# A change to a kernel

A Trainium2 kernel in raw Bass. Each change is traced through the code before it is run; then its result is given, and at the end why.

## The inputs

From the reference program:

~~~python
D_MODEL = 2048
BATCH = 1
SEQ = 256
DEPTH = 1
N_MEM = 256
MLA_HEADS = 16
QK_NOPE_DIM = 128
QK_ROPE_DIM = 64
V_HEAD_DIM = 128
KV_LORA_RANK = 512
QK_HEAD_DIM = QK_NOPE_DIM + QK_ROPE_DIM
SOFTMAX_SCALE = QK_HEAD_DIM ** -0.5
ROPE_THETA = 10000.0
Q_BLOCK = 128
LRU_WIDTH = D_MODEL
LRU_BLOCKS = 16
LRU_BLOCK_DIM = LRU_WIDTH // LRU_BLOCKS
LRU_CONV_WIDTH = 4
LRU_C = 8.0
X_HEADS = 4
X_HEAD_DIM = 128
D_FF = 5632
FFN_CONV_WIDTH = 3
EPS = 1e-6
Q_COLS = MLA_HEADS * QK_HEAD_DIM
IN_SIZES = (Q_COLS, KV_LORA_RANK, QK_ROPE_DIM, LRU_WIDTH, LRU_WIDTH, D_MODEL, D_MODEL)
IN_COLS = sum(IN_SIZES)
IN_SPLIT_IDX = tuple(int(v) for v in np.cumsum(IN_SIZES)[:-1])
kernel_name = "hybrid_mla_rglru_gated_merge_layer"
~~~

The reference program's inputs, by name, type and shape:

~~~text
x: float32 [1, 256, 2048]
mem: float32 [1, 256, 2048]
positions: int32 [1, 256]
g_pre_mix: float32 [1, 2048]
g_post_mix: float32 [1, 2048]
w_in: float32 [1, 2048, 11840]
g_ckv: float32 [1, 512]
w_ukv: float32 [1, 512, 4096]
w_o_mla: float32 [1, 2048, 2048]
w_conv_lru: float32 [1, 4, 2048]
b_conv_lru: float32 [1, 2048]
w_rg: float32 [1, 16, 128, 128]
b_rg: float32 [1, 16, 128]
w_ig: float32 [1, 16, 128, 128]
b_ig: float32 [1, 16, 128]
lru_lambda: float32 [1, 2048]
w_o_lru: float32 [1, 2048, 2048]
w_out: float32 [1, 2048, 2048]
g_pre_x: float32 [1, 2048]
g_post_x: float32 [1, 2048]
g_mem: float32 [1, 2048]
w_cq: float32 [1, 2048, 512]
w_ck: float32 [1, 2048, 512]
w_cv: float32 [1, 2048, 512]
w_co: float32 [1, 512, 2048]
g_pre_ffn: float32 [1, 2048]
g_post_ffn: float32 [1, 2048]
w_up: float32 [1, 2048, 11264]
w_fconv: float32 [1, 3, 11264]
b_fconv: float32 [1, 11264]
w_down: float32 [1, 5632, 2048]
~~~

## The kernel

This version passes the check below. Parts that the changes do not touch are left out, as marked.

~~~python
from contextlib import ExitStack
import concourse.bass as bass
from concourse import mybir
F32 = mybir.dt.float32
F32R = mybir.dt.float32r
I32 = mybir.dt.int32
ALU = mybir.AluOpType
ACT = mybir.ActivationFunctionType
AX = mybir.AxisListType.X
P = 128
D = 2048
T = 256
KT = D // P
# ... lines 14 to 21 left out
EPS = 1e-6
SLOTS = 4
LEAD = 2
OFF_CKV = HEADS * QH
OFF_LX = OFF_CKV + RANK + ROPE
OFF_LY = OFF_LX + D
OFF_GM = OFF_LY + D
OFF_GL = OFF_GM + D
X_BANKS = [5, 6, 7, 1, 2]
# ... lines 31 to 37 stand in the diff
SCALE = QH ** -0.5
TERMS = [(0, 0), (1, 0), (0, 1)]
XSCALE = 128 ** -0.5
Q_ORDER = [1, 2, 0]
NEG = -1e30
G_PRE_MIX, G_POST_MIX, G_PRE_X, G_POST_X, G_MEM, G_PRE_FFN, G_POST_FFN, B_CONV = range(0, 128, 16)
W_CONV, B_RG, B_IG, LAM, G_CKV = 128, 192, 208, 224, 240
W_F, B_F = 256, 640
class Phase:
    def __init__(self, after, trips, ends, crosses=True):
        self.trips, self.ends, self.n = trips, ends, len(ends)
# ... lines 49 to 73 left out
class Tally:
    def __init__(self, eng, sem):
        self.eng, self.sem, self.n, self.off = eng, sem, 0, 0
    def mark(self, ins):
        ins.then_inc(self.sem, 1)
        self.n += 1
        return ins
    def now(self):
        return self.off + self.n
    def wait(self):
        self.eng.wait_ge(self.sem, self.now())
    def link(self, ins):
        self.mark(ins)
        self.wait()
# ... lines 88 to 94 left out
PH_OL = Phase(PH_LRU, 4, [0, 0, 0, 2] * 2, crosses=False)
# ... lines 96 to 98 left out
PH_CV = Phase(PH_CQ, 1, [0, 2, 0, 2])
PH_CO = Phase(PH_CV, 1, [0] * 4)
PH_UP, PH_DN, _last = [], [], PH_CO
# ... lines 102 to 106 left out
def build(nc, a, out):
# ... lines 108 to 117 left out
    with ExitStack() as ctx:
        def sb(name, shape, dt=F32):
            return ctx.enter_context(nc.sbuf_tensor(name, shape, dt))
        def sem(name):
            return ctx.enter_context(nc.semaphore(name))
# ... lines 123 to 125 left out
        asp = sb("asp", [P, KT, 2 * T], F32R)
        big_a = sb("big_a", [P, KT, T])
        big_b = sb("big_b", [P, KT, T])
        scr = sb("scr", [P, 4096])
        cr = sb("cr", [P, 4, T])
        par = sb("par", [P, 6 * P])
        ident = sb("ident", [P, P])
        ones = sb("ones", [P, P])
# ... lines 134 to 138 left out
        nst = sb("nst", [P, 4, 20])
        ps = ctx.enter_context(nc.psum_tensor("ps", [P, 8, 512], F32))
        def s(c, n=1):
            return scr[:, c * T:(c + n) * T]
        a_tok = big_a[:, :, :].rearrange("p (m k) t -> p m (k t)", m=2)
        b_tok = big_b[:, :, :].rearrange("p (m k) t -> p m (k t)", m=2)
# ... lines 145 to 147 left out
        yg = scr[:, :].rearrange("p (m d) -> p m d", m=2)
        PROW = scr[:, 0:6 * P].rearrange("p (t c) -> p t c", c=P)
        GROW = scr[:, 6 * P:7 * P]
        ckv_tok = scr[:, 0:4 * T].rearrange("p (m d) -> p m d", m=2)
# ... lines 152 to 154 left out
        PR = [scr[:, 384 * e:384 * e + 384] for e in range(2)]
        PT = [scr[:, 2048 + 384 * e:2048 + 384 * e + 384] for e in range(2)]
        QRAW, QROPE, ROTT = s(11), s(12), s(13)
        QN = [s(14), s(15)]
        VC = scr[:, 768:1280].rearrange("p (m e d) -> p m e d", m=2, e=2)
        KC = [cur[:, e * T:(e + 1) * T] for e in range(2)]
        GW = cur[:, :].rearrange("p (g e j) -> p g e j", g=2, e=2)
        XR, XC, RG, IG = ([s(n), s(n + 1)] for n in (0, 2, 4, 6))
        TH, SQT, RC, YY = ([s(n), s(n + 1)] for n in (8, 10, 12, 14))
        OLG = [s(0, 2), s(2, 2)]
        CVT = scr[:, 0:4 * T].rearrange("p (m d) -> p m d", m=2)
        CKT = [s(12 + j) for j in range(4)]
        RR = s(11)
# ... lines 168 to 173 stand in the diff
        HID = [s(12), s(13)]
        landed = [sem(f"landed{n}") for n in range(SLOTS)]
        hi_done, lo_done, gemm_step = sem("hi_done"), sem("lo_done"), sem("gemm_step")
        cross_done, tile_out = sem("cross_done"), sem("tile_out")
        dve_self, pool_self = sem("dve_self"), sem("pool_self")
        x_in = [sem(f"x_in{n}") for n in range(8)]
        par_in, pos_in, gate_w_in, mem_in, x2_in = (
            sem(n) for n in ("par_in", "pos_in", "gate_w_in", "mem_in", "x2_in"))
        out_stored = sem("out_stored")
        consts_made, prow_zero, mask_made = sem("consts_made"), sem("prow_zero"), sem("mask_made")
        lam_exp, kv_cur = sem("lam_exp"), sem("kv_cur")
        g_in0, g_turned, g_ready = sem("g_in0"), sem("g_turned"), sem("g_ready")
        par_turned, par_ready = sem("par_turned"), sem("par_ready")
        x_sq, x_scaled, x_turned, x_hi, x_lo = (sem(n) for n in ("x_sq", "x_scaled", "x_turned", "x_hi", "x_lo"))
        ckv_mm, ckv_sq, ckv_out, ckv_scaled, ckv_turned, ckv_hi, ckv_lo = (
            sem(n) for n in ("ckv_mm", "ckv_sq", "ckv_out", "ckv_scaled", "ckv_turned", "ckv_hi", "ckv_lo"))
        var_ready, root_ready = sem("var_ready"), sem("root_ready")
        angle_ready, table_ready = sem("angle_ready"), sem("table_ready")
        rot_done, roped = sem("rot_done"), sem("roped")
        scores_done, neg_max, exps_done, sums_inv, probs_ready, probs_turned, probs_copied, pv_done, o_hi, o_lo = (
            sem(n) for n in ("scores_done", "neg_max", "exps_done", "sums_inv", "probs_ready", "probs_turned",
                             "probs_copied", "pv_done", "o_hi", "o_lo"))
        conv_done, gates_mm, gates_act, lru_t, lru_root, lru_a, lru_scan, y_act, hrg, hrg_hi, hrg_lo = (
            sem(n) for n in ("conv_done", "gates_mm", "gates_act", "lru_t", "lru_root", "lru_a", "lru_scan",
                             "y_act", "hrg", "hrg_hi", "hrg_lo"))
        lru_rc = sem("lru_rc")
        merged_out, m_turned, m_hi, m_lo = sem("merged_out"), sem("m_turned"), sem("m_hi"), sem("m_lo")
        mem_sq, mem_scaled, mem_turned, mem_hi, mem_lo = (
            sem(n) for n in ("mem_sq", "mem_scaled", "mem_turned", "mem_hi", "mem_lo"))
        rms_ready = sem("rms_ready")
        g_mix_in, wo_mm, wo_sq, wo_gain = (sem(n) for n in ("g_mix_in", "wo_mm", "wo_sq", "wo_gain"))
# ... lines 205 to 212 stand in the diff
        fin_sq, fin_out = sem("fin_sq"), sem("fin_out")
        def wo_ready(eng, n):
            if n % 4 == 3:
                eng.wait_ge(gemm_step, PH_WO.g0 + 8 * (n // 4 + 1))
            else:
                eng.wait_ge(wo_mm, 3 * (n // 4) + n % 4 + 1)
        def co_ready(eng, n):
            if n == 7:
                eng.wait_ge(gemm_step, PH_CO.g_end)
            else:
                eng.wait_ge(co_mm, n + 1)
        def wo_cols(n):
            return n // 2 % 2, slice((n // 4) * 1024 + (n % 2) * 512, (n // 4) * 1024 + (n % 2 + 1) * 512)
        def quarter(b):
            return slice(b * 512, (b + 1) * 512)
        def load_x(eng, m):
            for b in range(4):
                eng.dma_start(a_tok[:, m, quarter(b)], x_tok[:, m, quarter(b)]).then_inc(x_in[4 * m + b], 16)
        def load_rows(eng, rows):
            eng.wait_ge(prow_zero, 1)
            for tile, at, name in rows:
                src = a[name]
                if name == "w_fconv":
                    for kk in range(3):
                        eng.dma_start(PROW[0:2 * FT, tile + kk, :], src[0, kk].rearrange("(r c) -> r c", c=P)).then_inc(par_in, 16)
                    continue
                if name == "w_conv_lru":
                    src = src[0].rearrange("k (r c) -> (k r) c", c=P)
                elif name in ("b_rg", "b_ig"):
                    src = src[0]
                else:
                    src = src[0].rearrange("(r c) -> r c", c=P)
                n = src.shape[0]
                eng.dma_start(PROW[at:at + n, tile, :], src).then_inc(par_in, 16)
        def xst(h, n):
            at = 64 + 8 * h + 2 * n
# ... lines 249 to 258 left out
        def rounds(eng, ph, body, first_apart=False, last_apart=False):
            first, n = int(first_apart), ph.trips - last_apart
            if first_apart:
                body(0)
            if n - first == 1:
                body(first)
            else:
                with eng.Fori(first, n) as i:
                    body(i)
            if last_apart:
                body(ph.trips - 1)
        @block.sync
        def _(sp):
# ... lines 272 to 349 left out
            sp.dma_start(g_row, a["g_post_ffn"].to_broadcast([P, D])).then_inc(g_in, 16)
            for m in range(2):
                for b in range(4):
                    sp.wait_ge(fin_out, 4 * m + b + 1)
                    cols = slice(b * 512, (b + 1) * 512)
                    sp.dma_start(out_tok[:, m, cols], out_sb[:, m, cols]).then_inc(out_stored, 16)
            sp.wait_ge(out_stored, 128)
        @block.tensor
        def _(pe):
# ... lines 359 to 371 left out
            def feature_tile(ph, i, c, j, bank, slot, lhs, k0, kn, src, first, last, note):
                for k in range(kn):
                    x = src[:, k0 + k, :]
                    f, l = first and k == 0, last and k == kn - 1
                    parts = [1, 0] if l and not f else [0, 1]
                    for n, part in enumerate(parts):
                        w = T if part else 2 * T
                        mm = pe.matmul(ps[:, bank, 0:w], lhs(part, k), x[:, 0:w], start=(f and part == 0),
# ... lines 380 to 382 left out
            def token_tile(ph, bank, m, rhs, k0, kn, src, first, last, note):
                for k in range(kn):
                    f, l = first and k == 0, last and k == kn - 1
                    parts = [1, 0] if l and not f else [0, 1]
                    for n, part in enumerate(parts):
                        x = src[:, k0 + k, part * T + m * P:part * T + m * P + P]
                        if part:
                            o, r = ps[:, bank, 0:T], rhs(k, False)
                        else:
                            o, r = ps[:, bank, :], rhs(k, True)
                        mm = pe.matmul(o, x, r, start=(f and part == 0), stop=(l and n == 1))
                if note:
# ... lines 395 to 405 stand in the diff
                        ready(8 * h + k)
                    f, l = h == 0 and k == 0, h == 1 and k == 7
                    feature_tile(ph, i, c, 2 * u + j, 2 * u + j, c, lambda part, _, k=k, j=j: wtile(c, part, 8, k, j * P),
                                 8 * h + k, 1, src, f, l, l or (h == 0 and j == 1 and k == 7))
            def wide_unit(ph, i, u, src, between=None, ready=None):
                for c in (2 * u, 2 * u + 1):
                    wide_piece(ph, i, c, src, ready, paced=ready is not None)
                    if between:
                        between(c)
            def rows_mm(bank, src, k, m, c, cols, first, last):
                for t, (part, low) in enumerate(TERMS):
                    mm = pe.matmul(ps[:, bank, :], src[:, k, low * T + m * P:low * T + (m + 1) * P], wsp[:, c, part, cols],
                                   start=(first and t == 0), stop=(last and t == 2))
                return mm
            def token_piece(ph, i, c, src, banks, back=4):
# ... lines 421 to 436 left out
            pe.transpose(ps[:, 4, 0:P], GROW, ident[:, :]).then_inc(g_turned, 1)
# ... lines 438 to 486 left out
            def turn_ckv():
# ... lines 488 to 490 left out
                for j in range(RT):
                    for m in range(2):
                        at = (j % 2) * T + m * P
# ... lines 494 to 613 left out
            for p in range(16):
# ... lines 615 to 619 left out
                pair = (2 * (p % 8), 2 * (p % 8) + 1)
                for m, k in [(m, k) for m in range(2) for k in pair] if p == 0 else [(m, k) for k in pair for m in range(2)]:
                    if p == 0 and k == 0:
                        pe.wait_ge(tile_out, PH_OL.t_end - 2 + 2 * m)
                    for b in range(2):
                        at = (k % 2) * 1024 + b * 512
# ... lines 626 to 648 left out
            for c in range(4):
                wide_piece(PH_CQ, 0, c, hsp, ready=lambda k: pe.wait_ge(x2_lo, k + 1))
# ... lines 651 to 671 left out
            for c in range(4):
                arrive(PH_CV, 0, c)
                u, h = c // 2, c % 2
                for m in range(2):
# ... lines 676 to 680 left out
                    for k in range(8):
                        f, l = h == 0 and k == 0, h == 1 and k == 7
                        token_tile(PH_CV, 2 * u + m, m, lambda _, two, k=k: rhs(k, two), 8 * h + k, 1, asp, f, l,
                                   l or (h == 0 and m == 1 and k == 7))
                if c == 0:
                    for h in range(XH):
                        x_scores(h)
                if c == 1:
                    for h in range(XH):
                        x_turn(h)
# ... lines 691 to 752 stand in the diff
                    pe.wait_ge(y_out, 8 * n)
                for k in range(fn - 4):
                    i, c = k // 4, k % 4
                    arrive(dn, i, c)
                    pe.wait_ge(hid_lo, f0 + k + 1)
                    for m in (1, 0):
                        if k == 0 and m == 0:
                            pe.wait_ge(tile_out, up.t_end)
# ... lines 761 to 763 left out
                i, last_ks = dn.trips - 1, range(fn - 4, fn)
# ... lines 765 to 784 left out
        def _(act):
            load_x(act, 1)
            def root(n, out_, in_, scale=1.0):
                act.wait_ge(var_ready, n)
                act.activation(out_, in_, ACT.Sqrt, scale=scale).then_inc(root_ready, 1)
            def hi(ph, i, c):
                p0 = ph.p0 + c
                if isinstance(i, int) and ph.p(i, c) >= PIECES:
                    return
                if c >= SLOTS and c - SLOTS < ph.n:
                    act.wait_ge(gemm_step, ph.g(i, ph.used[c - SLOTS]))
                elif not isinstance(i, int) or ph.g(i, 0) > 0:
                    act.wait_ge(gemm_step, ph.g(i, 0))
                act.wait_ge(landed[p0 % SLOTS], ph.landed(i, c))
                n = piece_size(ph, c)
                act.activation(wsp[:, p0 % SLOTS, 0, 0:n], raw[:, p0 % SLOTS, 0:n], ACT.Copy).then_inc(hi_done, 1)
            def cross(ph, i, j, slot=None, bank=None, scaled=None):
                slot = j % 4 if slot is None else slot
                bank = j % 4 if bank is None else bank
# ... lines 804 to 815 left out
            for b in range(4):
                for m in range(2):
                    act.wait_ge(x_in[4 * m + b], 16)
                    act.activation(b_tok[:, m, quarter(b)], a_tok[:, m, quarter(b)], ACT.Square,
                                   accum_out=nst[:, 3, 4 * m + b:4 * m + b + 1]).then_inc(x_sq, 1)
# ... lines 821 to 823 left out
            def x_high(ks):
                for k in ks:
                    act.wait_ge(x_turned, k - k % 2 + 2)
                    act.activation(hsp[:, k, 0:T], ps[:, X_BANKS[k // 2 % 5], (k % 2) * T:(k % 2 + 1) * T], ACT.Copy,
                                   scale=par[:, G_PRE_MIX + k:G_PRE_MIX + k + 1]).then_inc(x_hi, 1)
# ... lines 829 to 848 left out
            for j in range(RT):
                act.wait_ge(ckv_turned, j - j % 2 + 2)
                act.activation(asp[:, j, 0:T], ps[:, 5 + j // 2, (j % 2) * T:(j % 2 + 1) * T], ACT.Copy,
                               scale=par[:, G_CKV + j:G_CKV + j + 1]).then_inc(ckv_hi, 1)
# ... lines 853 to 869 left out
            def attention(u, ph, i, between):
# ... lines 871 to 875 left out
                for e in range(2):
                    act.wait_ge(neg_max, u * 2 + e + 1)
                    for q in range(2):
                        n = 2 * e + q
                        blk = PR[e][:, P * q:P * q + P * (q + 1)]
                        act.activation(blk, blk, ACT.Exp, bias=st[:, 12 + n:13 + n],
                                       accum_out=st[:, 16 + n:17 + n]).then_inc(exps_done, 1)
# ... lines 883 to 964 left out
            def o_lru(i):
                first, last = (isinstance(i, int) and i == n for n in (0, PH_OL.trips - 1))
# ... lines 967 to 981 left out
            def mem_high(ks):
                for k in ks:
                    act.wait_ge(mem_turned, k - k % 2 + 2)
                    act.activation(asp[:, k, 0:T], ps[:, 4 + (k // 2) % 4, (k % 2) * T:(k % 2 + 1) * T], ACT.Copy,
                                   scale=par[:, G_MEM + k:G_MEM + k + 1]).then_inc(mem_hi, 1)
            def square(out_, in_, norm, m, b):
                return act.activation(out_, in_, ACT.Square, accum_out=nst[:, norm, 4 * m + b:4 * m + b + 1])
# ... lines 989 to 1010 left out
            def x2_high(ks):
                for k in ks:
                    act.wait_ge(x2_turned, k - k % 2 + 2)
                    act.activation(hsp[:, k, 0:T], ps[:, 4 + (k // 2) % 4, (k % 2) * T:(k % 2 + 1) * T], ACT.Copy,
                                   scale=par[:, G_PRE_X + k:G_PRE_X + k + 1]).then_inc(x2_hi, 1)
            def x2_square(ns):
                for n in ns:
# ... lines 1018 to 1021 left out
                    square(junk[n % 2], a_tok[:, m, quarter(b)], 1, m, b).then_inc(x2_sq, 1)
            for c in range(4):
                hi(PH_CK, 0, c + LEAD)
                if c == 0:
# ... lines 1026 to 1028 left out
                    act.dma_start(g_res, a["g_post_x"].to_broadcast([P, D])).then_inc(g_x_in, 16)
# ... lines 1030 to 1045 left out
            def x_exps(h):
                act.wait_ge(neg_max, HEADS + h + 1)
                for q in range(2):
                    act.activation(XP[h][:, q, :], ps[:, 4 + h, q * T:(q + 1) * T], ACT.Exp,
                                   bias=xst(h, 1)[:, q:q + 1], scale=nst[:, 1, 16 + q:17 + q], accum_out=xst(h, 2)[:, q:q + 1]).then_inc(exps_done, 1)
            def x_copy(h):
                act.wait_ge(probs_turned, HEADS + h + 1)
                act.activation(XP[h], ps[:, 4 + h, :].rearrange("p (m t) -> p m t", m=2), ACT.Copy).then_inc(probs_copied, 1)
            def co_hi(h):
                act.wait_ge(pv_done, HEADS // 2 + h + 1)
                act.activation(hsp[:, h, 0:T], ps[:, 4 + h, 0:T], ACT.Copy).then_inc(o_hi, 1)
            for c in range(4):
                hi(PH_CV, 0, c + LEAD)
# ... lines 1059 to 1065 left out
                        x_copy(h)
            for h in range(2):
                co_hi(h)
            for e in range(2):
                cross(PH_CV, 0, 2 + e)
            hi(PH_CO, 0, 2)
# ... lines 1072 to 1084 stand in the diff
                    if 4 * m + b >= 2:
# ... lines 1086 to 1114 stand in the diff
                    pair(0)
# ... lines 1116 to 1125 stand in the diff
                    for e in range(2):
                        act.wait_ge(up_conv, i * 4 + 2 * f0 + e + 1)
# ... lines 1128 to 1134 stand in the diff
                        act.activation(hsp[:, bass.ds(i * 2 + e, 1), 0:T].rearrange("p a t -> p (a t)"), HID[e],
# ... lines 1136 to 1143 stand in the diff
                def dn_round(i):
                    for c in range(4):
                        hi(dn, i, c + LEAD)
                rounds(act, dn, dn_round, last_apart=(n == len(GROUPS) - 1))
            act.wait_ge(lo_done, PIECES)
            for m in range(2):
                for b in range(4):
                    act.wait_ge(y_out, 8 * (len(GROUPS) - 1) + 4 * m + b + 1)
                    act.activation(sq_junk[:, b * 512:(b + 1) * 512], y_tok[:, m, b * 512:(b + 1) * 512], ACT.Square,
                                   accum_out=st[:, 40 + 4 * m + b:41 + 4 * m + b]).then_inc(fin_sq, 1)
                root(9 + m, st[:, 4 + m:5 + m], st[:, 2 + m:3 + m])
        @block.vector
        def _(dve):
            own = Tally(dve, dve_self)
            def lo(ph, i, c):
                p0 = ph.p0 + c
                if isinstance(i, int) and ph.p(i, c) >= PIECES:
                    return
                dve.wait_ge(hi_done, ph.p(i, c) + 1)
                n, slot = piece_size(ph, c), p0 % SLOTS
                dve.tensor_tensor(wsp[:, slot, 1, 0:n], raw[:, slot, 0:n], wsp[:, slot, 0, 0:n].bitcast(F32),
                                  ALU.subtract).then_inc(lo_done, 1)
            def add(ph, i, j, dst, slot=None, bank=None):
                slot = j % 4 if slot is None else slot
                bank = j % 4 if bank is None else bank
# ... lines 1169 to 1172 left out
            def small_rms(n, src_sem, count):
                dve.wait_ge(src_sem, count)
                dve.tensor_scalar(st[:, 2:4], st[:, 0:2], 1.0 / D, EPS, ALU.mult, ALU.add).then_inc(var_ready, 1)
                dve.wait_ge(root_ready, n)
                newton(st[:, 2:4], st[:, 4:6], st[:, 6:8], st[:, 26:28])
            def newton(v, root_, r0, r):
                own.link(dve.reciprocal(r0, root_))
                own.link(dve.tensor_tensor(r, r0, r0, ALU.mult))
                own.link(dve.tensor_tensor(r, r, v, ALU.mult))
                own.link(dve.tensor_scalar(r, r, -0.5, 1.5, ALU.mult, ALU.add))
                ins = dve.tensor_tensor(r, r, r0, ALU.mult)
                ins.then_inc(rms_ready, 1)
                rms_n[0] += 1
                dve.wait_ge(rms_ready, rms_n[0])
            rms_n = [0]
            def tok_rms(n, norm, ms, sq_sem, count):
                v, root_, r0, r = (nst[:, norm, at + ms.start:at + ms.stop] for at in (8, 10, 12, 14))
                dve.wait_ge(sq_sem, count)
                own.link(dve.tensor_reduce(v, nst[:, norm, 0:8].rearrange("p (m b) -> p m b", m=2)[:, ms, :], AX, ALU.add))
                dve.tensor_scalar(v, v, 1.0 / D, EPS, ALU.mult, ALU.add).then_inc(var_ready, 1)
                dve.wait_ge(root_ready, n)
                newton(v, root_, r0, r)
# ... lines 1195 to 1231 left out
            for to in (0, 64):
                ins = dve.tensor_tensor(KRAW[to:to + 64, :], ps[64:P, 4, 0:T], cr[64:P, 3, :], ALU.add)
# ... lines 1234 to 1264 left out
            def q_out(ph, i):
# ... lines 1266 to 1268 left out
                for n, b in enumerate(Q_ORDER):
                    dve.wait_ge(cross_done, ph.x(i, n) + 1)
                    if b == 0:
                        ins = dve.tensor_tensor(QN[0], ps[:, b, 0:T], cr[:, n, :], ALU.add)
                    else:
                        for src, dst, to in moves[b]:
                            ins = dve.tensor_tensor(dst[to, :], ps[src, b, 0:T], cr[src, n, :], ALU.add)
# ... lines 1276 to 1287 left out
            e_, s_, s2, p_ = st[:, 48:64], st[:, 32:48], st[:, 64:80], st[:, 80:96]
# ... lines 1289 to 1349 left out
            def lru(i):
# ... lines 1351 to 1360 left out
                for d in (1, 2, 3):
                    for e in range(2):
                        dve.wait_ge(dve_self, own.now() - 1 + (e if d == 3 else 0))
                        ins = dve.scalar_tensor_tensor(out=XC[e][:, d:T], in0=XR[e][:, 0:T - d],
# ... lines 1365 to 1398 left out
            def o_lru(i):
                first, last = (isinstance(i, int) and i == n for n in (0, PH_OL.trips - 1))
# ... lines 1401 to 1423 left out
            def wo_gains(ns):
                for n in ns:
                    dve.wait_ge(wo_sq, n + 1)
                    m, cols = wo_cols(n)
                    dve.tensor_tensor(b_tok[:, m, cols], ps[:, n, :], g_res[:, cols], ALU.mult).then_inc(wo_gain, 1)
            def make_diag(norm, m):
                dve.tensor_scalar(diag[m], ident[:, :], nst[:, norm, 14 + m:15 + m], None, ALU.mult).then_inc(diag_made, 1)
# ... lines 1431 to 1468 left out
            for c in range(4):
# ... lines 1470 to 1475 left out
                if c == 2:
                    tok_rms(5, 1, slice(0, 2), x2_sq, 8)
                    dve.tensor_scalar(nst[:, 1, 16:18], nst[:, 1, 14:16], XSCALE, None, ALU.mult).then_inc(x2_scale, 1)
                    dve.tensor_scalar(nst[:, 1, 18:20], nst[:, 1, 14:16], -XSCALE, None, ALU.mult).then_inc(x2_scale, 1)
            def x_max(h):
# ... lines 1481 to 1483 left out
                dve.tensor_tensor(xst(h, 1), xst(h, 0), nst[:, 1, 18:20], ALU.mult).then_inc(neg_max, 1)
# ... lines 1485 to 1490 left out
            def co_lo(h):
                dve.wait_ge(o_hi, HEADS // 2 + h + 1)
                dve.tensor_tensor(hsp[:, h, T:2 * T], ps[:, 4 + h, 0:T], hsp[:, h, 0:T].bitcast(F32), ALU.subtract).then_inc(o_lo, 1)
# ... lines 1494 to 1503 left out
            for h in range(2):
                co_lo(h)
            for e in range(2):
                add(PH_CV, 0, 2 + e, CVT[:, e, T:2 * T]).then_inc(tile_out, 1)
            lo(PH_CO, 0, 2)
# ... lines 1509 to 1547 stand in the diff
                    def unit(v):
                        for e in range(2):
                            dve.wait_ge(tile_out, up.t(i, 2 * v + e) + 1)
                            dve.tensor_tensor(UR[2 * v + e], cr[:, 2 * v + e, :], RR, ALU.mult).then_inc(up_ready, 1)
                        for e in range(2):
                            m = i * 2 + f0 + e + v * FT
                            dve.wait_ge(up_bias, i * 4 + 2 * f0 + 2 * v + e + 1)
                            buf, src = UC[2 * v + e], UR[2 * v + e]
                            own.mark(dve.scalar_tensor_tensor(out=buf[:, 1:T], in0=src[:, 0:T - 1], scalar=col(W_F + P, m),
                                                              in1=buf[:, 1:T], op0=ALU.mult, op1=ALU.add))
                        for e in range(2):
                            m = i * 2 + f0 + e + v * FT
                            dve.wait_ge(dve_self, own.now() - 1 + e)
# ... lines 1561 to 1594 stand in the diff
                        m = hsp[:, bass.ds(i * 2 + e, 1), :].rearrange("p a t -> p (a t)")
                        dve.tensor_tensor(m[:, T:2 * T], HID[e], m[:, 0:T].bitcast(F32), ALU.subtract).then_inc(hid_lo, 1)
                    assert own.n == base[0] + 4
# ... lines 1598 to 1605 stand in the diff
                own.n, own.off = base[0] + 4 * up.trips, 0
                def dn_y(m, b):
                    if n < len(GROUPS) - 1 and (m, b) == (1, 3):
                        dve.wait_ge(gemm_step, dn.g_end)
                    else:
                        dve.wait_ge(dn_done, 7 * n + 4 * m + b + 1)
                    y, src = y_tok[:, m, b * 512:(b + 1) * 512], ps[:, 4 * m + b, :]
                    if n == 0:
                        dve.tensor_copy(y, src).then_inc(y_out, 1)
                    else:
                        dve.tensor_tensor(y, y, src, ALU.add).then_inc(y_out, 1)
                with dve.Fori(0, dn.trips - 1) as i:
                    for c in range(4):
                        lo(dn, i, c + LEAD)
                lo(dn, dn.trips - 1, 2)
                lo(dn, dn.trips - 1, 3)
# ... lines 1622 to 1628 left out
            def gain(m, b):
                cols = slice(b * 512, (b + 1) * 512)
                dve.wait_ge(y_out, 8 * (len(GROUPS) - 1) + 4 * m + b + 1)
                own.mark(dve.tensor_tensor(yg[:, m, cols], y_tok[:, m, cols], g_row[:, cols], ALU.mult))
            def fin_rms(m):
                v, root_, r0, r = (st[:, at + m:at + m + 1] for at in (2, 4, 6, 26))
                dve.wait_ge(fin_sq, 4 * m + 4)
                own.link(dve.tensor_reduce(st[:, 48 + m:49 + m], st[:, 40 + 4 * m:44 + 4 * m], AX, ALU.add))
                dve.tensor_scalar(v, st[:, 48 + m:49 + m], 1.0 / D, EPS, ALU.mult, ALU.add).then_inc(var_ready, 1)
                dve.wait_ge(root_ready, 9 + m)
                newton(v, root_, r0, r)
            def fin(m, b):
                cols = slice(b * 512, (b + 1) * 512)
                dve.scalar_tensor_tensor(out=out_sb[:, m, cols], in0=yg[:, m, cols], scalar=st[:, 26 + m:27 + m],
                                         in1=x3_tok[:, m, cols], op0=ALU.mult, op1=ALU.add).then_inc(fin_out, 1)
# ... lines 1644 to 1660 left out
        def _(pool):
# ... lines 1662 to 1711 left out
            for (f0, fn), up in zip(GROUPS, PH_UP):
                def up_round(i):
                    for e in range(2):
                        done = i * 2 + f0 + e
                        pool.wait_ge(gelu_done, done + 1)
                        pool.wait_ge(up_conv, i * 4 + 2 * f0 + 2 + e + 1)
                        if not isinstance(i, int) or f0:
                            pool.wait_ge(hid_lo, i * 2 + f0)
                        pool.tensor_tensor(HID[e], UC[e], UC[2 + e], ALU.mult).then_inc(hid_out, 1)
# ... lines 1721 to 1739 left out
~~~

## The check

Each version is built for the chip and then run in the instruction-level simulator with its race detector on. The run must end, and the outputs must be finite and agree with the reference within bounds. A version can fail by a data race, a semaphore race, a deadlock, NaN or inf, wrong values, a read of memory that it has not written, or a refusal by the build. The simulator fills memory that was never written with NaN and refuses most reads of bytes that still belong to an earlier tile.

## Change 1, to the kernel above

~~~diff
--- before.py
+++ after.py
@@ -31,7 +31,7 @@
 X_LATER = [(4, 5), (6, 7, 8, 9), (10, 11, 12, 13, 14, 15)]
 X2_TURNS = [range(0), range(8), range(8, 12), range(12, 16)]
 X2_EVICTS = [range(0), range(0), range(8), range(8, 12)]
-X3_BANKS = [[(0, 0, 4), (1, 4, 4), (2, 8, 4), (3, 12, 4)], [(4, 0, 2), (5, 2, 2), (6, 4, 3), (7, 7, 3), (2, 10, 3), (3, 13, 3)]]
+X3_BANKS = [2, 3, 4, 5, 6, 7, 2, 3]
 TWO_PI = (6.28125, 0.0019350051879882812, 3.019916050561733e-07)
 MAGIC = 12582912.0
 PI = 3.141592653589793
@@ -168,6 +168,7 @@
         g_res = scr[:, 4 * T:12 * T]
         junk, junk3 = ([scr[:, n * T:(n + 2) * T] for n in at] for at in ((0, 2), (12, 14)))
         diag = [mask[:, m * P:(m + 1) * P] for m in range(2)]
+        x3_junk = scr[:, 0:2048]
         CQ = [big_b[:, j, :] for j in range(XH)]
         XP = [big_b[:, n:n + 2, :] for n in (4, 6, 8, 10)]
         UR, UC = [s(0), s(1), s(4), s(5)], [s(2), s(3), s(6), s(7)]
@@ -205,8 +206,8 @@
         x2_out, x2_sq, x2_scale, x2_turned, x2_hi, x2_lo = (
             sem(n) for n in ("x2_out", "x2_sq", "x2_scale", "x2_turned", "x2_hi", "x2_lo"))
         g_x_in, co_mm, co_sq, co_gain, diag_made = (sem(n) for n in ("g_x_in", "co_mm", "co_sq", "co_gain", "diag_made"))
-        x3_turned, x3_hi, x3_lo, x3_out, x3_sq, rr_mm = (
-            sem(n) for n in ("x3_turned", "x3_hi", "x3_lo", "x3_out", "x3_sq", "rr_mm"))
+        x3_turned, x3_hi, x3_lo, x3_sq, rr_mm = (sem(n) for n in ("x3_turned", "x3_hi", "x3_lo", "x3_sq", "rr_mm"))
+        x3_out = [sem(f"x3_out{m}") for m in range(2)]
         up_ready, up_bias, up_conv, gelu_done, hid_out, hid_hi, hid_lo = (
             sem(n) for n in ("up_ready", "up_bias", "up_conv", "gelu_done", "hid_out", "hid_hi", "hid_lo"))
         dn_done, y_out, g_in = sem("dn_done"), sem("y_out"), sem("g_in")
@@ -395,11 +396,13 @@
                     mm.then_inc(gemm_step, 1)
             def wtile(slot, part, kn, k, c0, cn=P):
                 return wsp[:, slot, part, 0:2048 // kn * kn].rearrange("p (k c) -> p k c", k=kn)[:, k, c0:c0 + cn]
-            def wide_piece(ph, i, c, src, ready=None, paced=False):
+            def wide_piece(ph, i, c, src, ready=None, paced=False, halfway=None):
                 u, h = c // 2, c % 2
                 arrive(ph, i, c)
                 order = [(j, k) for k in range(8) for j in range(2)] if paced else [(j, k) for j in range(2) for k in range(8)]
                 for j, k in order:
+                    if halfway and j == 1 and k == 0:
+                        halfway()
                     if k == 0 and h == 0:
                         claim(ph, i, 2 * u + j)
                     if ready and j == 0:
@@ -691,62 +694,67 @@
                 if c == 2:
                     for h in range(2):
                         x_pv(h)
-            def co(c, m):
+            def co(c, m, bs=range(4)):
                 arrive(PH_CO, 0, c)
                 pe.wait_ge(o_lo, HEADS // 2 + (XH if m else c + 1))
-                for b in range(4):
-                    if c == 0 and m == 0 and b % 2 == 0:
+                for b in bs:
+                    if (c, m) == (0, 0) and b % 2 == 0:
                         pe.wait_ge(tile_out, PH_CV.t_end - 2 + b)
                     mm = rows_mm(4 * m + b, hsp, c, m, c, quarter(b), c == 0, c == 3)
                     if c == 3 and (m, b) != (1, 3):
                         mm.then_inc(co_mm, 1)
-                if m:
+                if m and bs[-1] == 3:
                     mm.then_inc(gemm_step, 1)
-            def turn_x3(m):
-                pe.wait_ge(diag_made, m + 1)
-                if m:
-                    pe.wait_ge(x3_lo, KT)
-                for bank, k0, kn in X3_BANKS[m]:
-                    for k in range(k0, k0 + kn):
-                        cols = slice(k * P, (k + 1) * P)
-                        o = ps[:, bank, (k - k0) * P:(k - k0 + 1) * P]
-                        pe.matmul(o, a_tok[:, m, cols], ident[:, :], start=True, stop=False)
-                        mm = pe.matmul(o, b_tok[:, m, cols], diag[m], start=False, stop=True)
-                    mm.then_inc(x3_turned, 1)
+            def turn_x3(m, ks):
+                for k in ks:
+                    if k % 4 == 0:
+                        pe.wait_ge(x3_out[m], k // 4 + 1)
+                    if k == 4:
+                        pe.wait_ge(co_gain, 8)
+                        pe.wait_ge(co_sq, 8)
+                    if k == 12:
+                        pe.wait_ge(x3_lo, 4)
+                    at = (k % 2) * T + m * P
+                    mm = pe.transpose(ps[:, X3_BANKS[k // 2], at:at + P], a_tok[:, m, k * P:(k + 1) * P], ident[:, :])
+                    if m:
+                        mm.then_inc(x3_turned, 1)
+            def keep_warm(count):
+                for _ in range(count):
+                    pe.matmul(ps[:, 1, 0:P], ident[:, :], ident[:, :], start=True, stop=True)
             co(0, 0)
             x_pv(2)
             x_pv(3)
-            for c in range(1, 4):
-                co(c, 0)
-            for c in range(3):
-                co(c, 1)
-            turn_x3(0)
-            co(3, 1)
-            turn_x3(1)
+            co(1, 0)
+            co(0, 1)
+            co(1, 1)
+            for m in range(2):
+                for b in range(4):
+                    for c in (2, 3):
+                        co(c, m, [b])
+            turn_x3(0, range(4))
+            keep_warm(2)
+            turn_x3(0, range(4, 8))
+            keep_warm(5)
+            turn_x3(1, range(8))
             for n, ((f0, fn), up, dn) in enumerate(zip(GROUPS, PH_UP, PH_DN)):
                 enter(up, [0, 1, 2, 3])
                 if n:
                     pe.wait_ge(y_out, 8 * n - 4)
-                def up_round(i, first=False, second=False):
+                def up_round(i, first=False):
                     def x3_ready(k):
-                        pe.wait_ge(x3_lo, KT + k + 1)
-                    def rr_sum(c):
-                        if c == 0:
-                            pe.wait_ge(diag_made, 4)
+                        if k in (3, 7):
                             for m in range(2):
-                                mm = pe.matmul(ps[:, 4, m * P:(m + 1) * P], ones[:, :], diag[m], start=True, stop=True)
-                            mm.then_inc(rr_mm, 1)
-                    wide_unit(up, i, 0, asp, between=rr_sum if second else None, ready=x3_ready if first else None)
-                    if first:
-                        pe.wait_ge(x3_lo, 2 * KT)
-                    wide_unit(up, i, 1, asp)
-                if n == 0:
-                    up_round(0, first=True)
-                    up_round(1, second=True)
-                    with pe.Fori(2, up.trips) as i:
-                        up_round(i)
-                else:
-                    rounds(pe, up, up_round)
+                                turn_x3(m, range(k + 5, k + 9))
+                        pe.wait_ge(x3_lo, k + 1)
+                    def rr_sum():
+                        pe.wait_ge(diag_made, 2)
+                        for m in range(2):
+                            mm = pe.matmul(ps[:, 4, m * P:(m + 1) * P], ones[:, :], diag[m], start=True, stop=True)
+                        mm.then_inc(rr_mm, 1)
+                    wide_unit(up, i, 0, asp, ready=x3_ready if first else None)
+                    wide_piece(up, i, 2, asp)
+                    wide_piece(up, i, 3, asp, halfway=rr_sum if first else None)
+                rounds(pe, up, up_round, first_apart=(n == 0))
                 def dn_mm(c, k, m, b, first, last):
                     return rows_mm(4 * m + b, hsp, k, m, c, quarter(b), first, last)
                 if n:
@@ -1072,13 +1080,20 @@
             for h in range(2, XH):
                 co_hi(h)
             hi(PH_CO, 0, 3)
-            def x3_high(m, groups):
-                for n in groups:
-                    bank, k0, kn = X3_BANKS[m][n]
-                    act.wait_ge(x3_turned, 4 * m + n + 1)
-                    for k in range(k0, k0 + kn):
-                        act.activation(asp[:, k, m * P:(m + 1) * P], ps[:, bank, (k - k0) * P:(k - k0 + 1) * P], ACT.Copy,
-                                       scale=par[:, G_PRE_FFN + k:G_PRE_FFN + k + 1]).then_inc(x3_hi, 1)
+            def x3_high(ks):
+                for k in ks:
+                    act.wait_ge(x3_turned, k - k % 2 + 2)
+                    act.activation(asp[:, k, 0:T], ps[:, X3_BANKS[k // 2], (k % 2) * T:(k % 2 + 1) * T], ACT.Copy,
+                                   scale=par[:, G_PRE_FFN + k:G_PRE_FFN + k + 1]).then_inc(x3_hi, 1)
+            def x3_square(m):
+                act.wait_ge(x3_out[m], 4)
+                if m:
+                    act.wait_ge(x3_sq, 1)
+                else:
+                    act.wait_ge(co_gain, 8)
+                act.activation(x3_junk, a_tok[:, m, :], ACT.Square, accum_out=nst[:, 3, 8 + m:9 + m]).then_inc(x3_sq, 1)
+            hi(PH_CO, 0, 4)
+            hi(PH_CO, 0, 5)
             for m in range(2):
                 for b in range(4):
                     co_ready(act, 4 * m + b)
@@ -1086,29 +1101,23 @@
                         act.wait_ge(co_sq, 4 * m + b - 1)
                     square(junk3[b % 2], ps[:, 4 * m + b, :], 2, m, b).then_inc(co_sq, 1)
                 root2(6 + m, 2, slice(m, m + 1))
-                if m == 0:
-                    hi(PH_CO, 0, 4)
-                    x3_high(0, range(4))
-            x3_high(1, range(4))
-            hi(PH_CO, 0, 5)
-            x3_high(1, range(4, 6))
+            x3_high(range(12))
+            hi(PH_UP[0], 0, 2)
+            x3_high(range(12, KT))
+            x3_square(0)
+            hi(PH_UP[0], 0, 3)
+            x3_square(1)
             for n, ((f0, fn), up, dn) in enumerate(zip(GROUPS, PH_UP, PH_DN)):
-                def up_round(i, first=False, split=False):
+                def up_round(i, first=False):
                     def bias(v):
                         for e in range(2):
                             act.wait_ge(up_ready, i * 4 + 2 * f0 + 2 * v + e + 1)
                             m = i * 2 + f0 + e + v * FT
                             act.activation(UC[2 * v + e], UR[2 * v + e], ACT.Identity, scale=col(W_F + 2 * P, m),
                                            bias=col(B_F, m)).then_inc(up_bias, 1)
-                    if not split:
+                    if not first:
                         for c in (2, 3):
                             hi(up, i, c)
-                            if first:
-                                for b in range(4):
-                                    act.wait_ge(x3_out, 4 * (c - 2) + b + 1)
-                                    if 4 * (c - 2) + b >= 2:
-                                        act.wait_ge(x3_sq, 4 * (c - 2) + b - 1)
-                                    square(junk3[b % 2], a_tok[:, c - 2, quarter(b)], 3, c - 2, b).then_inc(x3_sq, 1)
                     def pair(v):
                         for j in (2 * v, 2 * v + 1):
                             cross(up, i, j, scaled=None if first else i * 4 + 2 * f0 + j - 3)
@@ -1116,10 +1125,7 @@
                     if first:
                         root2(8, 3, slice(0, 2))
                         hi(up, i, 4)
-                        pair(1)
                         hi(up, i, 5)
-                        hi(up, i, 6)
-                        hi(up, i, 7)
                     bias(0)
                     if not first:
                         hi(up, i, 4)
@@ -1128,7 +1134,7 @@
                         act.activation(UC[e], UC[e], ACT.Gelu_apprx_tanh).then_inc(gelu_done, 1)
                     if not first:
                         hi(up, i, 5)
-                        pair(1)
+                    pair(1)
                     bias(1)
                     for e in range(2):
                         act.wait_ge(hid_out, i * 2 + f0 + e + 1)
@@ -1136,8 +1142,7 @@
                                        ACT.Copy).then_inc(hid_hi, 1)
                 if n == 0:
                     up_round(0, first=True)
-                    up_round(1, split=True)
-                    with act.Fori(2, up.trips) as i:
+                    with act.Fori(1, up.trips) as i:
                         up_round(i)
                 else:
                     rounds(act, up, up_round)
@@ -1509,39 +1514,55 @@
             for h in range(2, XH):
                 co_lo(h)
             lo(PH_CO, 0, 3)
-            def co_gains(m):
-                for b in range(4):
+            def co_gains(m, bs):
+                for b in bs:
                     dve.wait_ge(co_sq, 4 * m + b + 1)
                     dve.tensor_tensor(b_tok[:, m, quarter(b)], ps[:, 4 * m + b, :], g_res[:, quarter(b)],
                                       ALU.mult).then_inc(co_gain, 1)
-            def x3_low(m, groups):
-                for n in groups:
-                    bank, k0, kn = X3_BANKS[m][n]
-                    dve.wait_ge(x3_hi, KT * m + k0 + kn)
-                    for k in range(k0, k0 + kn):
-                        dve.scalar_tensor_tensor(out=asp[:, k, T + m * P:T + (m + 1) * P], in0=ps[:, bank, (k - k0) * P:(k - k0 + 1) * P],
-                                                 scalar=par[:, G_PRE_FFN + k:G_PRE_FFN + k + 1],
-                                                 in1=asp[:, k, m * P:(m + 1) * P].bitcast(F32),
-                                                 op0=ALU.mult, op1=ALU.subtract).then_inc(x3_lo, 1)
-            def x3_add(m):
-                for b in range(4):
-                    x = a_tok[:, m, quarter(b)]
-                    dve.scalar_tensor_tensor(out=x, in0=b_tok[:, m, quarter(b)], scalar=nst[:, 2, 14 + m:15 + m], in1=x,
-                                             op0=ALU.mult, op1=ALU.add).then_inc(x3_out, 1)
+            def x3_low(ks):
+                for k in ks:
+                    dve.wait_ge(x3_hi, k - k % 2 + 2)
+                    dve.scalar_tensor_tensor(out=asp[:, k, T:2 * T], in0=ps[:, X3_BANKS[k // 2], (k % 2) * T:(k % 2 + 1) * T],
+                                             scalar=par[:, G_PRE_FFN + k:G_PRE_FFN + k + 1], in1=asp[:, k, 0:T].bitcast(F32),
+                                             op0=ALU.mult, op1=ALU.subtract).then_inc(x3_lo, 1)
+            def x3_add(m, b):
+                x = a_tok[:, m, quarter(b)]
+                dve.scalar_tensor_tensor(out=x, in0=b_tok[:, m, quarter(b)], scalar=nst[:, 2, 14 + m:15 + m], in1=x,
+                                         op0=ALU.mult, op1=ALU.add).then_inc(x3_out[m], 1)
+            def co_norm(m):
+                v, root_, r0, r, vh, s_ = (nst[:, 2, at + m:at + m + 1] for at in (8, 10, 12, 14, 16, 18))
+                dve.wait_ge(co_sq, 4 * m + 4)
+                own.link(dve.tensor_reduce(s_, nst[:, 2, 4 * m:4 * m + 4], AX, ALU.add))
+                dve.tensor_scalar(v, s_, 1.0 / D, EPS, ALU.mult, ALU.add).then_inc(var_ready, 1)
+                own.mark(dve.tensor_scalar(vh, s_, -0.5 / D, -0.5 * EPS, ALU.mult, ALU.add))
+                co_gains(m, [3])
+                dve.wait_ge(root_ready, 6 + m)
+                own.link(dve.reciprocal(r0, root_))
+                own.link(dve.scalar_tensor_tensor(out=r, in0=r0, scalar=vh, in1=r0, op0=ALU.mult, op1=ALU.mult))
+                dve.scalar_tensor_tensor(out=r, in0=r, scalar=1.5, in1=r0, op0=ALU.add, op1=ALU.mult).then_inc(rms_ready, 1)
+                rms_n[0] += 1
+                dve.wait_ge(rms_ready, rms_n[0])
+            lo(PH_CO, 0, 4)
+            lo(PH_CO, 0, 5)
             dve.wait_ge(g_x_in, 16)
-            for m in range(2):
-                co_gains(m)
-                tok_rms(6 + m, 2, slice(m, m + 1), co_sq, 4 * m + 4)
-                make_diag(2, m)
-                if m == 0:
-                    lo(PH_CO, 0, 4)
-                    x3_low(0, range(4))
-            x3_low(1, range(4))
-            lo(PH_CO, 0, 5)
-            x3_low(1, range(4, 6))
+            co_gains(0, range(3))
+            co_norm(0)
+            x3_add(0, 0)
+            x3_add(0, 1)
+            co_gains(1, range(3))
+            co_norm(1)
+            x3_add(1, 0)
+            x3_add(1, 1)
+            x3_low(range(4))
+            x3_add(0, 2)
+            x3_add(1, 2)
+            x3_low(range(4, 8))
+            x3_add(0, 3)
+            x3_add(1, 3)
+            x3_low(range(8, KT))
             for n, ((f0, fn), up, dn) in enumerate(zip(GROUPS, PH_UP, PH_DN)):
                 n0 = own.n
-                def up_round(i, first=False, split=False):
+                def up_round(i, first=False):
                     def sums(v):
                         for j in (2 * v, 2 * v + 1):
                             add(up, i, j, cr[:, j, :]).then_inc(tile_out, 1)
@@ -1561,34 +1582,29 @@
                             buf, src = UC[2 * v + e], UR[2 * v + e]
                             dve.scalar_tensor_tensor(out=buf[:, 2:T], in0=src[:, 0:T - 2], scalar=col(W_F, m),
                                                      in1=buf[:, 2:T], op0=ALU.mult, op1=ALU.add).then_inc(up_conv, 1)
+                    lo(up, i, 2)
+                    lo(up, i, 3)
                     if first:
-                        for m in range(2):
-                            lo(up, i, 2 + m)
-                            x3_add(m)
-                        sums(0)
-                        tok_rms(8, 3, slice(0, 2), x3_sq, 8)
+                        v = nst[:, 3, 8:10]
+                        dve.wait_ge(x3_sq, 2)
+                        dve.tensor_scalar(v, v, 1.0 / D, EPS, ALU.mult, ALU.add).then_inc(var_ready, 1)
+                    sums(0)
+                    if first:
+                        dve.wait_ge(root_ready, 8)
+                        newton(v, nst[:, 3, 10:12], nst[:, 3, 12:14], nst[:, 3, 14:16])
                         for m in range(2):
                             make_diag(3, m)
-                        lo(up, i, 4)
-                        sums(1)
-                        lo(up, i, 5)
                         dve.wait_ge(rr_mm, 1)
                         own.link(dve.tensor_copy(RR, ps[:, 4, 0:T]))
                         base[0] = own.n
-                    own.n, own.off = base[0], i * 4
-                    if not first and not split:
-                        lo(up, i, 2)
-                        lo(up, i, 3)
-                    if not first:
-                        sums(0)
-                    unit(0)
-                    if first:
-                        lo(up, i, 6)
-                        lo(up, i, 7)
-                    else:
                         lo(up, i, 4)
                         lo(up, i, 5)
-                        sums(1)
+                    own.n, own.off = base[0], i * 4
+                    unit(0)
+                    if not first:
+                        lo(up, i, 4)
+                        lo(up, i, 5)
+                    sums(1)
                     unit(1)
                     for e in range(2):
                         dve.wait_ge(hid_hi, i * 2 + f0 + e + 1)
@@ -1598,8 +1614,7 @@
                 base = [own.n]
                 if n == 0:
                     up_round(0, first=True)
-                    up_round(1, split=True)
-                    with dve.Fori(2, up.trips) as i:
+                    with dve.Fori(1, up.trips) as i:
                         up_round(i)
                 else:
                     rounds(dve, up, up_round)
~~~

### Trace

1. The hunks in order.
- `X3_BANKS` becomes a flat list, so pair k//2 goes to banks 2,3,4,5,6,7,2,3.
- `x3_junk = scr[:, 0:2048]` is new.
- `x3_out` becomes two semaphores.
- `wide_piece` gains `halfway`.
- PE: `co` takes `bs`. `turn_x3` uses plain transposes. `keep_warm` writes bank 1. The `co` order changes. `x3_ready` and `rr_sum` are rewritten, and the round calls become `rounds(pe, up, up_round, first_apart=(n == 0))`.
- ACT: `x3_high` works per k and `x3_square` is new. CO pieces 4 and 5 and UP pieces 2 and 3 move earlier. Round 1 is no longer split off.
- DVE: `co_gains`, `x3_low` and `x3_add` are rewritten and `co_norm` is new. `make_diag(2, m)` is dropped, the first round is reordered and the loop runs `Fori(1, up.trips)`.

2. Does the new `co` order keep accumulation and counts? Bank 4m+b starts at c==0 and stops at c==3. PE issues (0,0), (1,0), (0,1), (1,1), then c=2,3 for each bank, so every bank sees c = 0,1,2,3. `if m and bs[-1] == 3` fires for co(0,1), co(1,1), co(2,1,[3]) and co(3,1,[3]), giving four steps. `co_mm` gets seven. ACT's `hi(PH_CO, 0, 4)` needs only co(0,1), whose `o_lo` wait is fed by `co_hi`/`co_lo`, issued earlier. Closed.

3. Is `co_norm` ordered and correct? `vh` is marked, and `own.link(dve.reciprocal(r0, root_))` waits for a count that includes it, so the pointer scalar is not stale. (r0·vh)·r0 = -0.5·v·r0², and then (r+1.5)·r0 is the Newton step. The wait on `rms_ready` precedes `x3_add`, so `b_tok` has been written. Columns 16 to 19 of `nst` fit in 20. Closed.

4. Does `keep_warm` overwrite a live bank 1? It follows `pe.wait_ge(x3_out[0], 1)`. `x3_add(0, 0)` comes after `co_norm(0)`, and all four gains of m=0 lie before that, each after its `co_sq`. Bank 1 is free. Banks 2 and 3 are free for k=0..3 by the same wait, and banks 4 and up by `co_gain` 8 and `co_sq` 8 at k==4. Closed.

5. Does `x3_junk` overlap live data? Columns 0:2048 cover part of `g_res` (1024:3072) and all of `UR`/`UC`. `act.wait_ge(co_gain, 8)` ends the `g_res` reads. `dve.wait_ge(x3_sq, 2)` precedes the first `unit(0)`. Closed.

6. Which PE instructions turn k=8..15? Before the group loop PE issues `turn_x3(0, range(4))`, `turn_x3(0, range(4, 8))` and `turn_x3(1, range(8))`. Only m=1 increments, so `x3_turned` stands at 8. The rest sit in `x3_ready`: at k=3 range(8,12), at k=7 range(12,16). That function is passed by `ready=x3_ready if first else None`, so the value of `first` in trip 0 decides.

7. What is `first` in PE trip 0? The removed code called `up_round(0, first=True)`. The new call is `rounds(pe, up, up_round, first_apart=(n == 0))`. The helper reads `if first_apart:` then `body(0)`, with one argument. The definition is `def up_round(i, first=False):` and nothing in its body reassigns `first`. PE therefore runs trip 0 with `first` False: `ready` is None, `paced` is False and `halfway` is None. ACT and DVE still call `up_round(0, first=True)`, so only PE lost the flag.

8. What orders PE's reads of `asp` in that trip? After its last transpose PE runs `enter(up, ...)`, `arrive(up, 0, 0)` and the claims (bodies left out), then matmuls with `src=asp` that read `asp[:, 0, 0:2T]`, then k=1, 2 and so on. The first UP pieces are lowered by `lo(PH_CO, 0, 4)` and `lo(PH_CO, 0, 5)`, issued before any `x3_low`, so a weight-arrival wait cannot cover `asp`. Bank claims concern PSUM. Both the old and new `x3_ready` carry the `pe.wait_ge(x3_lo, ...)` for this data, and it is now never issued.

9. Who writes those bytes then? ACT's `x3_high` writes `asp[:, k, 0:T]` once `x3_turned` reaches 2, and in time up to k=7 with 8. DVE's `x3_low` writes `asp[:, k, T:2 * T]` after `x3_hi`. DVE places `x3_add(0, 2)` and `x3_add(1, 2)` between lows 3 and 4, so lows 4..7 come late. PE meanwhile streams k=0..7 for j=0 and again for j=1, straight after the k=7 transpose of m=1. PE signals the writers through `x3_turned` but waits for neither, so reads and writes of `asp[:, 0..7]` are unordered. The Trainium skill's architecture page says the engines are independent and that unsynchronised access to one memory is a hazard.

10. What happens later? ACT at k=8 waits for `x3_turned` 10 while the count stays at 8. DVE at k=8 waits for `x3_hi` 10. `lo(up, 0, 2)` is behind that, so PE stops at `arrive` for piece 2. `rr_mm` is never incremented either. This is a certain hang, but it is reached only after PE has gone through pieces 0 and 1, reading `asp` beside its writers.

11. Could unwritten bytes of `asp` be met first? PH_CV used `asp` as its source for k up to 15 in both halves, so the bytes hold old finite data, not NaN.

12. Remaining places: banks 2 and 3 for k=12..15 would be guarded by `x3_lo` 4. `diag_made` 2 fits two `make_diag(3, m)` calls. `own.n` rises by 4 per trip, matching the assertion. On DVE, moving CO pieces 4 and 5 early follows the same hi order as ACT.

13. Weighing: both faults come from one lost argument. The unordered `asp` accesses between PE and ACT/DVE are met first and exist on every schedule. The hang at `x3_turned` 10 follows if the race is not reported. The forecast is a data race on `asp`, with the hang as the alternative.

Verdict before the run: it fails with a data race (chance of passing: 2 in 100).

### Result

The version failed with a data race.

~~~text
RaceCondition: Single-core race (core 0)
READ(asp) without proper synchronization with prior op WRITE(asp) which is Activation instruction #640, but this READ is only synchronized with Activation instructions through #639.
Prior Instruction I-7521 : ACT Activation wait:S[x3_turned]>=2 out=[dt.float32r@asp_set:[[8192, 128], [1, 256]]] in=[dt.float32@ps_set+1024:[[4096, 128], [1, 256]], 0, dt.float32@par_set+80:[[768, 128], [1, 1]], 0] func=ActivationFunctionType.Copy  update:S[x3_hi]++1
Current Instruction I-4530 :  PE Matmult wait:S[tile_out]>=130 out=[dt.float32@ps_set:[[4096, 128], [1, 512]]] in=[dt.float32r@asp_set:[[8192, 128], [1, 512]], dt.float32r@wsp_set:[[16384, 128], [1, 128]]] start_tensor_calc=True stop_tensor_calc=False tile_size=(128, 128) tile_position=(0, 0) 
~~~

## Trying a fix

Step 7 found this fault: `rounds` calls `body(0)`, so PE's trip 0 loses `first=True`. Matmult I-4530 carries only a `tile_out` wait, 130, and reads `asp` against Activation #640, an `x3_high` write waiting for `x3_turned` 2. The repair must pass the flag on PE, as ACT and DVE do.

~~~diff
--- before.py
+++ after.py
@@ -755,5 +755,10 @@
                     wide_piece(up, i, 2, asp)
                     wide_piece(up, i, 3, asp, halfway=rr_sum if first else None)
-                rounds(pe, up, up_round, first_apart=(n == 0))
+                if n == 0:
+                    up_round(0, first=True)
+                    with pe.Fori(1, up.trips) as i:
+                        up_round(i)
+                else:
+                    rounds(pe, up, up_round)
                 def dn_mm(c, k, m, b, first, last):
                     return rows_mm(4 * m + b, hsp, k, m, c, quarter(b), first, last)
~~~

With the flag back, each `x3_ready(k)` waits for `x3_lo` k+1 before PE reads `asp`, and k=3 and k=7 issue the last turns, so `x3_turned` reaches 16. `rr_sum` waits for two diagonals and signals `rr_mm`, which DVE needs. The waits form no cycle in the printed code. The risk is a second fault, hidden so far, in the moved weight pieces or in the first round; their left-out waits cannot be recounted. A pass is likelier. Chance of passing: 86 in 100.

The patched version passed the check.

The run confirms the lost flag: with it passed, the version passes the simulator's check; it was not run on a chip. The patch cures the fault, since it restores the waits on `x3_lo`, the turns of k=8..15 and `rr_sum` rather than quieting the check. It gives up only the `first_apart` form of the call, which ACT and DVE do not use for this group either. No other printed place shows the slip.

## Why change 1 failed

When one engine reads SBUF bytes that another engine has to write first, a wait or a chain of waits must order the read after the write. The message names such a read on PE with no order after ACT's write, and the code shows the wait that is not issued. The Trainium skill's architecture page calls unsynchronised access to the same memory a real hazard. An increment of `x3_turned` by PE releases ACT but does not make PE wait for ACT's write. Before the change, `up_round(0, first=True)` brought in `pe.wait_ge(x3_lo, KT + k + 1)`.

A chip would be harmed too: PE could multiply stale `asp`. In addition `x3_turned` stops at 8 while `x3_high` needs 10 at k=8, so the code gives a hang (not run).

The trace in hindsight. The decisive step was 7, with steps 8 and 9 giving the unordered `asp` accesses; these hold. Step 8 leans on `enter`, `arrive` and `claim`, which are left out; the failing run settles that they do not order this read of `asp`. Step 11 rests on the printed `token_tile(PH_CV, ...)` call with `asp` as its source. The hang of step 10 was not run; it is absent from the patched version, where `x3_ready` turns k=8..15.

To carry over. When direct calls that pass a flag are folded into a loop helper, check that the helper forwards the flag, and list the waits and instructions that hang on it in each engine.
